# A change to a kernel

A Trainium2 kernel in raw Bass. Each change is traced through the code before it is run; then its result is given, and at the end why.

## The inputs

From the reference program:

~~~python
D_MODEL = 1024
BATCH = 1
SEQ = 256
DEPTH = 2
DEC_BATCH = 8
DEC_SEQ = 8
PAST_LEN = 2048
PAGE_SIZE = 128
N_EVEN = (DEPTH + 1) // 2
N_ODD = DEPTH // 2
NORM_EPS = 1e-6
MLA_HEADS = 8
MLA_NOPE = 64
MLA_ROPE = 32
MLA_V = 64
MLA_Q_RANK = 384
MLA_KV_RANK = 256
MLA_LAT = MLA_KV_RANK + MLA_ROPE
MLA_SCALE = (MLA_NOPE + MLA_ROPE) ** -0.5
ROPE_THETA = 10000.0
Q_BLOCK = 128
RWKV_HEADS = 8
RWKV_HEAD = 64
RWKV_DIM = RWKV_HEADS * RWKV_HEAD
RWKV_W_LORA = 64
RWKV_A_LORA = 64
RWKV_G_LORA = 128
RWKV_PROJ = 3 * RWKV_DIM + RWKV_W_LORA + RWKV_A_LORA + RWKV_G_LORA
RWKV_SPLITS = [RWKV_DIM, 2 * RWKV_DIM, 3 * RWKV_DIM, 3 * RWKV_DIM + RWKV_W_LORA, 3 * RWKV_DIM + RWKV_W_LORA + RWKV_A_LORA]
RWKV_LN_EPS = 64e-5
EVEN_IN = MLA_Q_RANK + MLA_LAT + RWKV_PROJ
EVEN_MIX = MLA_HEADS * MLA_V + RWKV_DIM
GLA_HEADS = 4
GLA_DK = 128
GLA_DV = 256
GLA_KDIM = GLA_HEADS * GLA_DK
GLA_VDIM = GLA_HEADS * GLA_DV
GLA_GATE_RANK = 16
GLA_GATE_NORM = 16.0
GLA_CHUNK = 64
D_FF = 2816
~~~

The reference program's inputs, by name, type and shape:

~~~text
x_prompt: float32 [1, 256, 1024]
x_sample: float32 [8, 8, 1024]
cache_mla: float32 [1, 160, 128, 288]
state_rwkv: float32 [1, 8, 8, 64, 64]
state_rwkv_shift: float32 [1, 8, 1792]
state_gla: float32 [1, 8, 4, 128, 256]
page_table: int32 [8, 16]
norm_mix_even: float32 [1, 1024]
norm_ffn_even: float32 [1, 1024]
w_in_even: float32 [1, 1024, 2464]
mla_q_norm: float32 [1, 384]
mla_kv_norm: float32 [1, 256]
mla_w_uq: float32 [1, 384, 768]
mla_w_uk: float32 [1, 256, 8, 64]
mla_w_uv: float32 [1, 256, 8, 64]
rwkv_mu: float32 [1, 1792]
rwkv_w0: float32 [1, 512]
rwkv_w2: float32 [1, 64, 512]
rwkv_a0: float32 [1, 512]
rwkv_a2: float32 [1, 64, 512]
rwkv_g2: float32 [1, 128, 512]
rwkv_k_k: float32 [1, 8, 64]
rwkv_k_a: float32 [1, 8, 64]
rwkv_r_k: float32 [1, 8, 64]
rwkv_ln_g: float32 [1, 8, 64]
rwkv_ln_b: float32 [1, 8, 64]
w_out_even: float32 [1, 1024, 1024]
ffn_w_gu_even: float32 [1, 1024, 5632]
ffn_w_down_even: float32 [1, 2816, 1024]
norm_mix_odd: float32 [1, 1024]
norm_ffn_odd: float32 [1, 1024]
w_in_odd: float32 [1, 1024, 3088]
gla_a2: float32 [1, 16, 512]
gla_ab: float32 [1, 512]
gla_norm: float32 [1, 4, 256]
w_out_odd: float32 [1, 1024, 1024]
moe_router: float32 [1, 1024, 8]
moe_w_gu: float32 [1, 8, 1024, 7168]
moe_w_down: float32 [1, 8, 3584, 1024]
final_norm: float32 [1024]
~~~

## The kernel

This version passes the check below. Parts that the changes do not touch are left out, as marked.

~~~python
from contextlib import ExitStack
import numpy as np
import concourse.bass as bass
from concourse import mybir
F32 = mybir.dt.float32
F32R = mybir.dt.float32r
I32 = mybir.dt.int32
ALU = mybir.AluOpType
ACT = mybir.ActivationFunctionType
AX_X = mybir.AxisListType.X
P = 128
D = 1024
DC = D // P
SEQ, NB, DS = 256, 8, 8
TOK = SEQ + NB * DS
TILES = [(0, P), (P, P), (2 * P, NB * DS)]
PAST, PAGE = 2048, 128
NPAGE = PAST // PAGE
H = 8
NOPE, ROPE, VD = 64, 32, 64
QR, KVR = 384, 256
LAT = KVR + ROPE
# ... lines 23 to 32 left out
DFF, DFE = 2816, 3584
# ... lines 34 to 105 left out
    cols, at, parts = {}, 0, []
# ... lines 107 to 114 left out
        self.sem, self.n = sem, 0
# ... lines 116 to 120 left out
def model(nc, A, O):
# ... lines 122 to 124 left out
    def sem(name):
        names[0] += 1
        layer_sems.append(nc.alloc_semaphore(f"{name}_{names[0]}"))
        return layer_sems[-1]
# ... lines 129 to 137 left out
    def sbuf(scope, name, shape, dt=F32):
        names[0] += 1
        return scope.enter_context(nc.sbuf_tensor(f"{name}_{names[0]}", shape, dt))
    with ctx:
        CC, _ = constants()
        consts = sbuf(ctx, "consts", [P, sum(n for _, n in CC.values())])
        def C(name, rows=P, lo=0, hi=None):
            at, n = CC[name]
            return consts[0:rows, at + lo:at + (n if hi is None else hi)]
# ... lines 147 to 182 left out
        at, r_ = 0, []
# ... lines 184 to 196 left out
        banks = ctx.enter_context(nc.psum_tensor("bank", [P, 8, 512], F32))
        ps = [banks[:, b, :] for b in range(8)]
        dve_order, act_order, pool_order, stored = (Signal(ctx.enter_context(nc.semaphore(x))) for x in (
            "dve_order", "act_order", "pool_order", "stored"))
        def dv(v, ins):
            done(v, ins, dve_order)
# ... lines 203 to 239 left out
        def rms_steps(name, src, chunks, gain, dst, width, eps=EPS, bank=7, scratch=None):
# ... lines 241 to 265 left out
        def projection(name, w_dram, pieces, outs, src, norm=None):
            NS, NSP, NBK = 4, 3, 8
            with ExitStack() as st:
# ... lines 269 to 273 left out
                landed = [sem(f"{name}_landed{i}") for i in range(NS)]
# ... lines 275 to 280 left out
                def shape(n):
# ... lines 282 to 288 left out
                with nc.Block() as block:
# ... lines 290 to 297 left out
                    def _(s):
                        if norm:
                            norm[2](s)
                        for i in range(len(pieces)):
                            if i >= NSP:
                                s.wait_ge(full, sum(o[0] <= i - NSP for o in outs))
                            s.wait_ge(landed[i % NS], 16 * (i // NS + 1))
# ... lines 305 to 341 left out
        with ExitStack() as ev:
# ... lines 343 to 348 left out
            with ExitStack() as ml:
# ... lines 350 to 353 left out
                table = sbuf(ml, "page_table", [1, NB * NPAGE], I32)
# ... lines 355 to 359 left out
                with ExitStack() as st:
                    NS, NSP, NBK = 4, 3, 6
# ... lines 362 to 374 left out
                    landed = [sem(f"proj_landed{i}") for i in range(NS)]
# ... lines 376 to 387 left out
                    with nc.Block() as block:
                        @block.sync
                        def _(sp):
                            w = A["w_in_even"][0].rearrange("(c p) n -> p c n", p=P)
                            def load_piece(i):
# ... lines 393 to 395 left out
                                sp.dma_start(piece_view(ring, i % NS, i), w[:, :, at:at + n]).then_inc(landed[i % NS], 16)
                            sp.dma_start(consts[:, 0:257], A["consts"][:, 0:257]).then_inc(ident_in, 16)
                            for t in range(2):
                                sp.dma_start(xtok[t], A["x_prompt"][0, t * P:(t + 1) * P, :]).then_inc(x_in[t], 16)
                            sp.dma_start(xtok[2][0:64, :], A["x_sample"].rearrange("b t d -> (b t) d")).then_inc(x_in[2], 16)
# ... lines 401 to 416 left out
                        def _(t):
                            t.wait_ge(ident_in, 16)
                            for g in range(6):
                                i, half = g // 2, g % 2
# ... lines 421 to 457 left out
                        def _(s):
# ... lines 459 to 463 left out
                            for g in range(0, 6, 2):
                                s.wait_ge(turned, g + 1)
                                i, half = g // 2, g % 2
# ... lines 467 to 471 left out
                            def split_hi(i):
                                if i >= NSP:
                                    s.wait_ge(full, sum(o[0] <= i - NSP for o in outs))
                                s.wait_ge(landed[i % NS], 16 * (i // NS + 1))
# ... lines 476 to 484 left out
                            for i in range(1, len(pieces)):
# ... lines 486 to 489 left out
                                if i == ROOT2_AT:
                                    s.wait_ge(sum2_full, 1)
                                    s.activation(rsq, ps[6][:, 0:TOK], ACT.Sqrt, bias=C("eps"), scale=1.0 / QR)
                                    s.activation(rskv, ps[7][:, 0:TOK], ACT.Sqrt, bias=C("eps"), scale=1.0 / KVR).then_inc(rt2_ready, 1)
                        @block.vector
                        def _(v):
                            for g in range(1, 6, 2):
                                v.wait_ge(turned, g + 1)
                                i, half = g // 2, g % 2
# ... lines 499 to 512 left out
                            def take(piece):
                                for n, (p_, _, width, dst) in enumerate(outs):
                                    if p_ == piece:
                                        v.wait_ge(full, n + 1)
                                        ins = v.tensor_tensor(dst, ps[n % NBK][0:width, 0:TOK], rstd[0:width, :], ALU.mult)
# ... lines 518 to 528 left out
                            for i in range(2, len(pieces)):
# ... lines 530 to 535 left out
                                for at, rs, dst, chunks, g in ((RSQ_AT, rsq, qcT, 3, "mla_q_norm"), (RSKV_AT, rskv, latT, 2, "mla_kv_norm")):
                                    if i == at:
                                        v.wait_ge(rt2_ready, 1)
                                        dv(v, v.reciprocal(rs, rs))
                                        for k in range(chunks):
                                            v.scalar_tensor_tensor(out=dst[:, k, :], in0=dst[:, k, :], scalar=V(g, k), in1=rs, op0=ALU.mult, op1=ALU.mult)
                            take(len(pieces) - 2)
                            take(len(pieces) - 1)
# ... lines 544 to 549 stand in the diff
                pgR = flat_hT[:, 2 * CB * NQ:2 * CB * NQ + 2 * NPAGE * ROPE].rearrange("p (b n r) -> p b n r", b=2, n=NPAGE)
                olS = mixT[:, 4:8, :].rearrange("p c t -> p (c t)")[:, 0:2 * H * 64].rearrange("p (c h q) -> p c h q", c=2, h=H)
                qsl = [qcT[:, :, :].rearrange("p c t -> p (c t)")[:, 0:512].rearrange("p (b q) -> p b q", b=NB), qhigh[:, :, :]]
                q_dram = nc.dram_tensor("q_rows_dram", [CB, 32, NB * NQ], F32).ap()
                q_in, q_in_pool = [sem(f"q_in_{x}") for x in ("first", "second")], [sem(f"q_in_pool_{x}") for x in ("even", "odd")]
# ... lines 555 to 587 stand in the diff
                         l_full, l_act, l_dve, lk_full, lk_ready, qp_ready) = (sem(x) for x in (
                             "ukt_full", "ukt_ready", "nope_full", "nope_ready", "rope_full", "rope_act", "rope_dve", "krope_full",
                             "krope_ready", "rot_full", "rot_free", "rot_cos", "qlat_full", "qlat_act", "qlat_dve", "latk_full", "latk_ready", "qp_ready"))
# ... lines 591 to 594 left out
                        top = sbuf(st, "prompt_max", [P, H, 2])
                        ntop = sbuf(st, "prompt_bias", [P, H, 2])
                        tot = sbuf(st, "prompt_sum", [P, H, 2])
                        inv = sbuf(st, "prompt_inv", [P, H, 2])
                        q_rope = sbuf(st, "q_rope", [ROPE, NB, NQ])
                        shifted = sbuf(st, "shifted", [P, TOK])
                        (p_score, p_top, p_exp, p_prob, p_turn, p_col, p_val, p_ol, p_uv, p_mix, q_turned, q_low, q_stored, table_ready, last_taken) = (
                            sem(x) for x in ("p_score", "p_top", "p_exp", "p_prob", "p_turn", "p_col", "p_val", "p_ol", "p_uv", "p_mix",
                                             "q_turned", "q_compact", "q_stored", "table_ready", "last_cols_taken"))
                        STEPS = H + 4
                        with nc.Block() as block:
                            @block.sync
# ... lines 607 to 613 stand in the diff
                                sp.wait_ge(q_low, 2)
                                for c in range(2):
                                    sp.dma_start(q_dram[4 * c:4 * c + 4].rearrange("c r q -> (c r) q"), qsl[c].rearrange("p b q -> p (b q)")).then_inc(q_stored, 16)
                                sp.wait_ge(q_turned, 2)
                                sp.dma_start(q_dram[CB - 1], q_rope[:, :, :].rearrange("p b q -> p (b q)")).then_inc(q_stored, 16)
# ... lines 619 to 624 stand in the diff
                                g.wait_ge(r_dve, 1)
                                po(g, g.tensor_tensor(qpT[:, :, :], qpe, C("cos").rearrange("p (o t) -> p o t", o=1).to_broadcast([P, 2, TOK]), ALU.mult))
                                g.wait_ge(rot_free, 2)
                                po(g, g.tensor_tensor(qpT[:, :, :], qpT[:, :, :], qsw, ALU.add))
                                g.sem_inc(qp_ready, 1)
                                g.wait_ge(l_act, H)
                                g.wait_ge(l_dve, H)
                                for c in range(2):
                                    g.tensor_copy(qsl[c].rearrange("p b (h t) -> p b h t", h=H),
                                                  qlT[:, c, :, SEQ:TOK].rearrange("p h (b t) -> p b h t", b=NB)).then_inc(q_low, 1)
                                po(g, g.memset(shifted[:, :], 0.0))
                                g.wait_ge(last_taken, 1)
                                for c in range(RT):
                                    po(g, g.tensor_tensor(shifted[:, 1:SEQ], rwT[:, c, 0:SEQ - 1], V("rwkv_mu", c).to_broadcast([P, SEQ - 1]), ALU.mult))
                                    po(g, g.tensor_tensor(shifted[:, SEQ:TOK].rearrange("p (b t) -> p b t", t=DS)[:, :, 1:DS],
                                                          rwT[:, c, SEQ:TOK].rearrange("p (b t) -> p b t", t=DS)[:, :, 0:DS - 1],
                                                          V("rwkv_mu", c).rearrange("p (o t) -> p o t", o=1).to_broadcast([P, NB, DS - 1]), ALU.mult))
# ... lines 642 to 644 left out
                            def _(t):
# ... lines 646 to 650 left out
                                for pr in range(4):
                                    for c in range(2):
                                        mm = t.transpose(ps[4 + pr // 2][:, (pr % 2) * KVR + c * P:(pr % 2) * KVR + (c + 1) * P],
# ... lines 654 to 661 left out
                                t.matmul(ps[5][:, 0:TOK], C("krot", ROPE), kpe[:, :], start=True, stop=True).then_inc(k_full, 1)
                                for i in range(2 * H):
# ... lines 664 to 668 left out
                                    t.matmul(ps[i % 4][:, 0:TOK], ukT[(h % 2) * 64:(h % 2) * 64 + 64, h // 2, c * P:(c + 1) * P],
                                             qnT[(h % 2) * 64:(h % 2) * 64 + 64, h // 2, :], start=True, stop=True).then_inc(l_full, 1)
# ... lines 671 to 676 left out
                                    if i == 11:
                                        t.wait_ge(kro_ready, 1)
                                        t.wait_ge(rot_free, 2)
                                        for i_, (lo, r) in enumerate(TILES):
                                            for c_ in range(2):
                                                t.transpose(ps[4 + i_][0:r, c_ * P:(c_ + 1) * P], latT[:, c_, lo:lo + r], C("ident"))
                                            t.transpose(ps[4 + i_][0:r, KVR:LAT], kroT[0:ROPE, lo:lo + r], C("ident", ROPE, 0, ROPE)).then_inc(lk_full, 1)
                                def scores(h):
                                    if h >= 3:
                                        t.wait_ge(p_exp, h - 2)
                                    for q0, k1, at in ((0, P, 0), (P, SEQ, P)):
                                        for c in range(3):
                                            rows = slice(ROPE * (h % 4), ROPE * (h % 4) + ROPE)
                                            if c < 2:
                                                t.matmul(ps[h % 3][:, at:at + k1], qlT[:, c, h, q0:q0 + P], latT[:, c, 0:k1], start=(c == 0), stop=False)
                                            else:
                                                mm = t.matmul(ps[h % 3][:, at:at + k1], qpT[rows, h // 4, q0:q0 + P], kroT[rows, 0:k1], start=False, stop=True,
                                                              tile_position=(ROPE * (h % 4), 0))
                                    mm.then_inc(p_score, 1)
# ... lines 696 to 723 left out
                                t.wait_ge(l_act, H)
                                t.wait_ge(l_dve, H)
# ... lines 726 to 742 left out
                            def _(s):
                                for i in range(4):
                                    s.wait_ge(n_full, i + 1)
                                    s.activation(qnT[:, i, :], ps[i][:, 0:TOK], ACT.Copy).then_inc(n_ready, 1)
                                s.wait_ge(r_full, 1)
                                s.activation(qpe[:, 0, :], ps[6][:, 0:TOK], ACT.Copy).then_inc(r_act, 1)
                                for i in range(0, 2 * H, 2):
                                    s.wait_ge(l_full, i + 1)
                                    s.activation(qlT[:, 0, i // 2, :], ps[i % 4][:, 0:TOK], ACT.Copy).then_inc(l_act, 1)
                                for i, (lo, r) in enumerate(TILES):
                                    s.wait_ge(lk_full, i + 1)
                                    s.activation(latK[0:r, i, :], ps[4 + i][0:r, 0:LAT], ACT.Copy).then_inc(lk_ready, 1)
# ... lines 755 to 774 left out
                            def _(v):
                                v.wait_ge(table_in.sem, 16)
                                v.tensor_scalar(table[:, :], table[:, :], 0, A["cache_mla"].shape[1] - 1, ALU.max, ALU.min).then_inc(table_ready, 1)
# ... lines 778 to 790 left out
                                for i in range(1, 2 * H, 2):
                                    v.wait_ge(l_full, i + 1)
                                    v.tensor_copy(qlT[:, 1, i // 2, :], ps[i % 4][:, 0:TOK]).then_inc(l_dve, 1)
# ... lines 794 to 798 left out
                                v.tensor_copy(q_rope[:, :, :].rearrange("p b (h t) -> p b h t", h=H),
                                              ps[7][0:ROPE, :].rearrange("p (h b t) -> p b h t", h=H, b=NB)).then_inc(q_turned, 1)
                                for h in range(STEPS + 1):
                                    if 0 <= h - 4 < H:
# ... lines 803 to 807 left out
                                    if h < H:
                                        v.wait_ge(p_score, h + 1)
# ... lines 810 to 815 left out
                                    if 0 <= h - 1 < H:
                                        o = h - 1
                                        v.wait_ge(p_exp, o + 1)
                                        dv(v, v.reciprocal(inv[:, o, :], tot[:, o, :]))
# ... lines 820 to 830 stand in the diff
                    prnew = mw[0:NQ, 3 * HALF * P + 2 * NQ:3 * HALF * P + 4 * NQ].rearrange("p (b q) -> p b q", b=2)
                    orow = mixT[:, 4:8, :].rearrange("p c t -> p (c t)")[:, 2 * H * 64:2 * H * 64 + KVR]
                    small = sbuf(st, "srows", [P, 8 + 2 + 8 * NB])
# ... lines 834 to 840 stand in the diff
                                         "other_max_full", "max_gap_ready", "part_ready", "part_total_ready", "both_totals_full", "weight_ready",
                                         "values_half", "values_full", "orow_ready", "orow_turned", "olat_ready", "newkeys_zeroed", "pages_turned", "ov_full"))
# ... lines 843 to 884 stand in the diff
                                t.wait_ge(ex_ready, b + 1)
                                t.wait_ge(pt_taken, 2 * b)
                                for i in range(HALF):
                                    mm = t.transpose(ps[4 + i // 4][:, (i % 4) * P:(i % 4 + 1) * P], Prow[:, i * P:(i + 1) * P], C("ident"))
                                    if i % 4 == 3:
                                        mm.then_inc(pt_full, 1)
                            def other_max(b):
# ... lines 892 to 895 left out
                                t.matmul(SMALL[:, 128:129], C("swap"), mrow[:, b:b + 1], start=True, stop=True).then_inc(other_full, 1)
                            def turn_new(b):
                                t.wait_ge(gap_ready, b + 1)
                                t.transpose(SMALL[0:NQ, 192:192 + NQ], pad[:, b % 2, :], C("ident", NQ, 0, NQ)).then_inc(new_full, 1)
                            def both_totals(b):
                                t.wait_ge(total_ready, b + 1)
                                t.wait_ge(new_taken, b + 1)
                                t.matmul(SMALL[:, 129:130], C("both"), total[:, b:b + 1], start=True, stop=True).then_inc(both_full, 1)
                            def values(b, quads):
                                t.wait_ge(pt_taken, 2 * b + quads + 1)
                                if quads == 0:
                                    t.wait_ge(o_ready, b)
# ... lines 908 to 914 stand in the diff
                                t.wait_ge(new_taken, b + 1)
                                t.matmul(VAL[0:64, 0:KVR], prnew[:, b % 2, :], latK[0:NQ, 2, 0:KVR], start=False, stop=True).then_inc(v_full, 1)
                            def turn_out(b):
                                t.wait_ge(o_ready, b + 1)
                                t.wait_ge(weight_ready, min(b + 2, NB))
                                t.wait_ge(ol_ready, b)
                                for c in range(2):
# ... lines 922 to 929 stand in the diff
                                turn_probs(b)
                                other_max(b)
# ... lines 932 to 950 left out
                            mm.then_inc(ov_full, 1)
                        @block.vector
# ... lines 953 to 966 stand in the diff
                            for b in range(NB):
                                turns(b + 2, (0, 1))
                                if b + 1 < NB:
                                    maximum(b + 1)
                                v.wait_ge(other_full, b + 1)
                                v.scalar_tensor_tensor(out=gap[:, b:b + 1], in0=SMALL[:, 128:129], scalar=mrow[:, b:b + 1], in1=mrow[:, b:b + 1],
                                                       op0=ALU.max, op1=ALU.subtract).then_inc(gap_ready, 1)
                                turns(b + 2, (2,))
                                v.wait_ge(part_ready, b + 1)
                                v.scalar_tensor_tensor(out=total[:, b:b + 1], in0=esum[:, b, 0:1], scalar=esum[:, b, 1:2], in1=part[:, b:b + 1],
                                                       op0=ALU.add, op1=ALU.mult).then_inc(total_ready, 1)
                                turns(b + 2, (3, 4))
                                v.wait_ge(both_full, b + 1)
                                dv(v, v.reciprocal(weight[:, b:b + 1], SMALL[:, 129:130]))
                                v.tensor_tensor(weight[:, b:b + 1], weight[:, b:b + 1], part[:, b:b + 1], ALU.mult).then_inc(weight_ready, 1)
                            v.wait_ge(ov_full, 1)
                            dv(v, v.tensor_copy(mixT[:, 0:4, SEQ:TOK], ps[4][:, 0:256].rearrange("p (g t) -> p g t", g=4)))
                        @block.scalar
                        def _(s):
                            def exponentials(b):
# ... lines 987 to 993 stand in the diff
                            def out_row(b):
                                s.wait_ge(weight_ready, b + 1)
                                s.wait_ge(v_full, b + 1)
                                s.activation(orow, VAL[:, 0:KVR], ACT.Copy, scale=weight[:, b:b + 1]).then_inc(o_ready, 1)
                            def out_cols(b):
                                s.wait_ge(ot_full, b + 1)
                                s.activation(olS[:, :, :, b * DS:(b + 1) * DS], SMALL[:, 0:2 * NQ].rearrange("p (c h q) -> p c h q", c=2, h=H), ACT.Copy)\
                                 .then_inc(ol_ready, 1)
                            exponentials(0)
                            for b in range(NB):
# ... lines 1004 to 1011 left out
                                s.activation(part[:, b:b + 1], gap[:, b:b + 1], ACT.Exp, scale=-SCALE).then_inc(part_ready, 1)
                                s.wait_ge(new_full, b + 1)
                                s.activation(prnew[:, b % 2, :], SMALL[0:NQ, 192:192 + NQ], ACT.Copy).then_inc(new_taken, 1)
# ... lines 1015 to 1021 left out
            with ExitStack() as rk:
# ... lines 1023 to 1032 left out
                with ExitStack() as st:
# ... lines 1034 to 1047 left out
                    (sh_full, lr_full, lr_ready, mixed, st_full, st_free, tg_ready, lo_full, lo_act, sq_ready,
                     kk_full, kk_var, kk_root, rn_ready, rx_ready, bc_full, kk_ready, ex_in, ex_out, bo_ready, bo_full, b_ready, k_ready, bks_ready, bonus_ready,
                     v_full, v_taken, row_full, row_act, ar_ready) = (sem(x) for x in (
# ... lines 1051 to 1069 left out
                    with nc.Block() as block:
# ... lines 1071 to 1083 left out
                        def _(v):
# ... lines 1085 to 1087 left out
                            v.tensor_tensor(rwT[:, :, SEQ:TOK:DS], rwT[:, :, SEQ:TOK:DS], shT[:, :, :], ALU.add).then_inc(mixed, 1)
# ... lines 1089 to 1187 left out
                        def _(s):
# ... lines 1189 to 1191 left out
                            for n in range(8):
                                s.wait_ge(lo_full, n + 1)
                                c = n % 4
                                dst, bias = (t3, "rwkv_w0") if n < 4 else (t5, "rwkv_a0")
                                s.activation(dst[:, c, :], ps[c][:, 0:TOK], ACT.Sigmoid, bias=V(bias, c)).then_inc(lo_act, 1)
# ... lines 1197 to 1199 left out
                            for i in range(3):
                                s.wait_ge(v_full, i + 1)
# ... lines 1202 to 1210 left out
                            s.activation(kF[:, :, :], t4, ACT.Exp, scale=HALF_E).then_inc(ex_out, 1)
                            s.activation(t3, t3, ACT.Exp, scale=-HALF_E).then_inc(ex_out, 1)
                            s.activation(bonus[:, :, :], t4, ACT.Exp, scale=-HALF_E).then_inc(ex_out, 1)
# ... lines 1214 to 1333 left out
                with ExitStack() as st:
# ... lines 1335 to 1358 left out
                    def four(bank, at):
# ... lines 1360 to 1574 left out
        with ExitStack() as od:
            FC, GU, KG, HALF = DFF // P, DFF // 256, DC // 2, 2048
# ... lines 1577 to 1606 left out
            with ExitStack() as st:
                NS, NSP = 4, 3
# ... lines 1609 to 1631 left out
                landed = [sem(f"landed{n}") for n in range(NS)]
# ... lines 1633 to 1641 left out
                def consumed(i):
                    if i < GU0:
                        return full, 2 * (i + 1)
                    if i < ODD0:
                        half = 0 if i < DN0 else dn[i - DN0][0]
# ... lines 1647 to 1659 left out
                with seam:
                    @block.sync
                    def _(sp):
# ... lines 1663 to 1668 left out
                        for i in range(PIECES):
# ... lines 1670 to 1679 left out
                            dst = ring[:, i % NS, 0:size(i)]
                            if i < GU0:
                                sp.dma_start(dst.rearrange("p (c n) -> p c n", c=DC), w_out[:, :, 256 * i:256 * (i + 1)]).then_inc(landed[i % NS], 16)
                            elif i < DN0:
                                g, half = divmod(i - GU0, 2)
# ... lines 1685 to 1687 left out
                            elif i < ODD0:
                                half, k, n = dn[i - DN0]
# ... lines 1690 to 1700 left out
                    def _(t):
# ... lines 1702 to 1739 left out
                        for i in range(GU0, DN0):
                            g, half = divmod(i - GU0, 2)
# ... lines 1742 to 1759 left out
                        for i in range(DN0, ODD0):
                            half, k0, n = dn[i - DN0]
# ... lines 1762 to 1775 left out
                        for n, (piece, at, width, tile, _) in enumerate(outs):
# ... lines 1777 to 1793 left out
                            if 0 <= wave < 4:
                                pair, quad = divmod(wave, 2)
# ... lines 1796 to 1910 left out
                    def _(v):
# ... lines 1912 to 1930 left out
                        def chain(wave):
                            pair, quad = divmod(wave, 2)
# ... lines 1933 to 2109 left out
            with ExitStack() as st:
                NS, NSP = 4, 3
# ... lines 2112 to 2125 left out
                landed = [sem(f"out_landed{n}") for n in range(NS)]
# ... lines 2127 to 2149 left out
                with nc.Block() as block:
                    @block.sync
                    def _(sp):
# ... lines 2153 to 2204 left out
                        for i, (lo, r) in enumerate(TILES):
                            sp.wait_ge(f_out, i + 1)
                            dst = (O["y_prompt"][0, lo:lo + r, :] if i < 2 else O["y_sample"].rearrange("b t d -> (b t) d"))
# ... lines 2208 to 2246 left out
                    def _(t):
# ... lines 2248 to 2332 left out
                        def rows(n):
# ... lines 2334 to 2764 left out
def kernel(**inputs):
# ... lines 2766 to 2768 left out
    arrays, A, O = {}, {}, {}
    for name, a in list(inputs.items()) + [("consts", constants()[1])]:
        a = np.ascontiguousarray(a)
        arrays[f"in_{name}"] = a
        A[name] = nc.dram_tensor(f"in_{name}", a.shape, mybir.dt.from_np(a.dtype), kind="ExternalInput").ap()
    for name, shape in _OUTS:
        O[name] = nc.dram_tensor(f"out_{name}", shape, F32, kind="ExternalOutput").ap()
# ... lines 2776 to 2778 left out
~~~

## The check

Each version is built for the chip and then run in the instruction-level simulator with its race detector on. The run must end, and the outputs must be finite and agree with the reference within bounds. A version can fail by a data race, a semaphore race, a deadlock, NaN or inf, wrong values, a read of memory that it has not written, or a refusal by the build. The simulator fills memory that was never written with NaN and refuses most reads of bytes that still belong to an earlier tile.

## Change 1, to the kernel above

~~~diff
--- before.py
+++ after.py
@@ -544,6 +544,7 @@
                 pages01 = sbuf(ml, "pages01", [P, 2, NPAGE, LAT])
                 pgT = sbuf(ml, "pgT", [P, 2, NPAGE, KVR])
                 page_in = [[sem(f"page_in{b}_{q}") for q in range(4)] for b in range(4)]
+                page_in_pool = [sem(f"page_in_pool{b}") for b in range(4)]
                 flat_hT = hT[:, :, :].rearrange("p c t -> p (c t)")
                 NQ, CB = H * DS, LAT // 32
                 qrep = flat_hT[:, 0:2 * CB * NQ].rearrange("p (b c q) -> p b c q", b=2, c=CB)
@@ -555,33 +556,42 @@
                 def load_queries(eng, b, landed):
                     for g in range(4):
                         eng.dma_start(qrep[32 * g:32 * g + 32, b % 2, :, :], q_dram[:, :, NQ * b:NQ * (b + 1)].rearrange("c r q -> r c q")).then_inc(landed, 16)
-                def page_rows(b, quads):
+                def page_rows(b, quads, engine=mybir.EngineType.SP):
                     rows = {}
                     for quad in quads:
                         at = b * NPAGE + 4 * quad
                         _, rows[quad] = nc.values_load_multi_w_load_instructions(
-                            table[0:1, at:at + 4], engines=(mybir.EngineType.SP,), min_val=0, max_val=A["cache_mla"].shape[1] - 1,
+                            table[0:1, at:at + 4], engines=(engine,), min_val=0, max_val=A["cache_mla"].shape[1] - 1,
                             skip_runtime_bounds_check_because="VectorE has clamped the table to the pool")
                     return rows
-                def load_pages(sp, b, dst, rows):
+                HALF = NPAGE // 2
+                def load_pages(eng, b, rows, landed=None):
                     for quad in rows:
                         for n in range(4):
-                            sp.dma_start(dst[:, 4 * quad + n, :], A["cache_mla"][0, bass.ds(rows[quad][n], 1)].rearrange("o p c -> (o p) c"))\
-                              .then_inc(page_in[b % 4][quad], 16)
-                QUADS, NT = (0, 2, 1, 3), 5
-                def turn(v, b, pages, e):
-                    quad = QUADS[min(e, 3)]
-                    v.wait_ge(page_in[b % 4][quad], 64 * (b // 4 + 1))
-                    if e < 4:
-                        four = slice(4 * quad, 4 * quad + 4)
-                        return v.transpose(pgT[:, b % 2, four, :], pages[:, four, 0:KVR])
-                    return v.transpose(pgR[:, b % 2, :, :], pages[:, :, KVR:LAT])
+                            eng.dma_start(pages[b % 4][quad // 2][:, 4 * (quad % 2) + n, :], A["cache_mla"][0, bass.ds(rows[quad][n], 1)].rearrange("o p c -> (o p) c"))\
+                               .then_inc(landed or page_in[b % 4][quad], 16)
+                QUADS, NT = (0, 2, 1, 3), 6
+                TURNS = ((0, False), (2, False), (1, False), (1, True), (3, False), (3, True))
+                def turn(v, b, e):
+                    quad, rope = TURNS[e]
+                    if quad == 3 and b >= 4:
+                        v.wait_ge(page_in_pool[b % 4], 64)
+                    else:
+                        v.wait_ge(page_in[b % 4][quad], 64 * (b // 4 + 1))
+                    half = pages[b % 4][quad // 2]
+                    if rope:
+                        return v.transpose(pgR[:, b % 2, HALF * (quad // 2):HALF * (quad // 2) + HALF, :], half[:, :, KVR:LAT])
+                    return v.transpose(pgT[:, b % 2, 4 * quad:4 * quad + 4, :], half[:, 4 * (quad % 2):4 * (quad % 2) + 4, 0:KVR])
                 with ExitStack() as qs:
-                    qlT = sbuf(qs, "qlT", [P, 2, H, TOK])
-                    qpT = sbuf(qs, "qpT", [P, 2, TOK])
+                    qlT = sbuf(ml, "qlT", [P, 2, H, TOK])
+                    pages3 = sbuf(ml, "pages3_low", [P, HALF, LAT])
+                    pages = [[pages01[:, b, 0:HALF, :], pages01[:, b, HALF:NPAGE, :]] for b in range(2)]
+                    pages += [[qlT[:, c, :, 0:LAT] for c in range(2)], [pages3[:, :, :], None]]
                     with ExitStack() as st:
-                        qnT = sbuf(st, "qnT", [P, 4, TOK])
-                        ukT = sbuf(st, "ukT", [P, 4, KVR])
+                        qpT = sbuf(st, "qpT", [P, 2, TOK])
+                        flat3 = pages3[:, :, :].rearrange("p n c -> p (n c)")
+                        qnT = flat3[:, 0:4 * TOK].rearrange("p (c t) -> p c t", c=4)
+                        ukT = flat3[:, 4 * TOK:4 * TOK + 4 * KVR].rearrange("p (a k) -> p a k", a=4)
                         ksw = sbuf(st, "ksw", [P, TOK])
                         qpe, qsw = hT[:, 0:2, :], mixT[:, 0:2, :]
                         (ukt_full, ukt_ready, n_full, n_ready, r_full, r_act, r_dve, k_full, kro_ready, rot_full, rot_free, cos_ready,
@@ -607,7 +617,7 @@
                             def _(sp):
                                 sp.wait_ge(table_ready, 1)
                                 for b in range(2):
-                                    load_pages(sp, b, pages01[:, b], page_rows(b, QUADS))
+                                    load_pages(sp, b, page_rows(b, QUADS))
                                 sp.wait_ge(lk_ready, 3)
                                 store(sp, O["new_mla_prompt"][0, 0].rearrange("(t p) c -> p t c", p=P), latK[:, 0:2, :])
                                 store(sp, O["new_mla_sample"][0].rearrange("b t c -> (b t) c"), latK[0:64, 2, :])
@@ -619,6 +629,14 @@
                                 sp.wait_ge(q_stored, 48)
                                 for b in range(2):
                                     load_queries(sp, b, q_in[b])
+                                sp.wait_ge(l_full, 2 * H)
+                                load_pages(sp, 3, page_rows(3, (0, 1)))
+                                low = page_rows(2, (0, 2))
+                                sp.wait_ge(p_score, H // 2)
+                                load_pages(sp, 2, low)
+                                high = page_rows(2, (1, 3))
+                                sp.wait_ge(p_score, H)
+                                load_pages(sp, 2, high)
                             @block.gpsimd
                             def _(g):
                                 g.wait_ge(r_act, 1)
@@ -820,11 +838,11 @@
                                         v.tensor_scalar(prow[:, o % NPR, 0:P], prow[:, o % NPR, 0:P], inv[:, o, 0:1], None, ALU.mult)
                                         v.tensor_scalar(prow[:, o % NPR, P:384], prow[:, o % NPR, P:384], inv[:, o, 1:2], None, ALU.mult).then_inc(p_prob, 1)
                                     if h < 2 * NT:
-                                        turn(v, h // NT, pages01[:, h // NT], h % NT)
+                                        turn(v, h // NT, h % NT)
                 with ExitStack() as st:
-                    pages23 = sbuf(st, "pages23", [P, 2, NPAGE, LAT])
-                    pages = [pages01[:, 0], pages01[:, 1], pages23[:, 0], pages23[:, 1]]
-                    HALF = NPAGE // 2
+                    pages3_high = sbuf(st, "pages3_high", [P, HALF, LAT])
+                    pages[3][1] = pages3_high[:, :, :]
+                    NEW_AT = 272
                     Prow = mw[:, 0:HALF * P]
                     pad = mw[0:NQ, HALF * P:HALF * P + 2 * NQ].rearrange("p (b k) -> p b k", b=2)
                     pr = mw[:, HALF * P + 2 * NQ:3 * HALF * P + 2 * NQ].rearrange("p (b i q) -> p b i q", b=2, i=HALF)
@@ -834,7 +852,7 @@
                     snew, mx2 = small[0:NQ, 0:8], small[:, 8:10]
                     mrow, bias, gap, part, total, weight = (small[:, 10 + NB * n:10 + NB * (n + 1)] for n in range(6))
                     esum = small[:, 10 + 6 * NB:10 + 8 * NB].rearrange("p (b o) -> p b o", o=2)
-                    BIG, SMALL, VAL = banks[:, 0:4, 0:256], ps[6], ps[7]
+                    SCORE, SMALL, VAL = [banks[:, 0:4, 256 * n:256 * n + 256] for n in range(2)], ps[6], ps[7]
                     (s_full, mx_ready, ex_ready, pt_full, pt_taken, new_full, new_taken, other_full, gap_ready, part_ready, total_ready, both_full, weight_ready,
                      v_half, v_full, o_ready, ot_full, ol_ready, zeroed, pg_turned, ov_full) = (
                         sem(x) for x in ("sscore_full", "smax_ready", "sexp_ready", "probs_turned", "probs_taken", "newprobs_turned", "newprobs_taken",
@@ -843,42 +861,48 @@
                     with nc.Block() as block:
                         @block.sync
                         def _(sp):
-                            for b in range(2, NB):
-                                rows = page_rows(b, QUADS)
-                                if b >= 4:
-                                    sp.wait_ge(v_half, b - 3)
-                                load_pages(sp, b, pages[b % 4], {q: rows[q] for q in QUADS[0:2]})
-                                if b >= 4:
-                                    sp.wait_ge(v_full, b - 3)
-                                load_pages(sp, b, pages[b % 4], {q: rows[q] for q in QUADS[2:4]})
+                            load_pages(sp, 3, page_rows(3, (2, 3)))
+                            for b in range(4, NB):
+                                rows = page_rows(b, (0, 2, 1))
+                                sp.wait_ge(v_half, b - 3)
+                                load_pages(sp, b, {q: rows[q] for q in (0, 2)})
+                                sp.wait_ge(v_full, b - 3)
+                                load_pages(sp, b, {1: rows[1]})
                             sp.wait_ge(stored.sem, stored.n)
                         @block.gpsimd
                         def _(g):
+                            g.memset(pad[:, 0, :], 0.0).then_inc(zeroed, 1)
                             for b in range(NB):
-                                if b >= 2:
-                                    g.wait_ge(new_full, b - 1)
-                                g.memset(pad[:, b % 2, :], 0.0).then_inc(zeroed, 1)
+                                if b + 1 < NB:
+                                    if b:
+                                        g.wait_ge(new_full, b)
+                                    g.memset(pad[:, (b + 1) % 2, :], 0.0).then_inc(zeroed, 1)
                                 if b + 2 < NB:
                                     g.wait_ge(s_full, b + 1)
                                     load_queries(g, b + 2, q_in_pool[b % 2])
+                                if 4 <= b + 3 < NB:
+                                    rows = page_rows(b + 3, (3,), mybir.EngineType.Pool)
+                                    g.wait_ge(v_full, b)
+                                    load_pages(g, b + 3, rows, page_in_pool[(b + 3) % 4])
                         @block.tensor
                         def _(t):
                             def scores(b):
                                 t.wait_ge(q_in[b] if b < 2 else q_in_pool[b % 2], 64 * max(b // 2, 1))
                                 if b >= 2:
                                     t.wait_ge(pg_turned, NT * (b - 1))
-                                t.wait_ge(ex_ready, b)
+                                if b >= 2:
+                                    t.wait_ge(ex_ready, b - 1)
                                 for c in range(CB):
                                     for half in range(2):
                                         few = slice(HALF * half, HALF * half + HALF)
                                         for k in range(4):
                                             rows = slice(32 * k, 32 * k + 32)
                                             keys = pgT[rows, b % 2, few, 32 * c:32 * c + 32] if c < CB - 1 else pgR[rows, b % 2, few, :]
-                                            t.matmul(ps[k][64 * half:64 * half + 64, 0:256].rearrange("p (i r) -> p i r", i=HALF), qrep[rows, b % 2, c, :], keys,
+                                            t.matmul(SCORE[b % 2][64 * half:64 * half + 64, k, :].rearrange("p (i r) -> p i r", i=HALF), qrep[rows, b % 2, c, :], keys,
                                                      start=(c == 0), stop=(c == CB - 1), tile_position=(32 * k, 64 * half))
                                 new = slice(SEQ + b * DS, SEQ + (b + 1) * DS)
                                 for c in range(3):
-                                    mm = t.matmul(ps[0][0:64, 256:256 + DS], qsl[c][:, b, :] if c < 2 else qrep[0:ROPE, b % 2, CB - 1, :],
+                                    mm = t.matmul(SMALL[0:64, NEW_AT + DS * (b % 2):NEW_AT + DS * (b % 2) + DS], qsl[c][:, b, :] if c < 2 else qrep[0:ROPE, b % 2, CB - 1, :],
                                                   latT[:, c, new] if c < 2 else kroT[0:ROPE, new], start=(c == 0), stop=(c == 2))
                                 mm.then_inc(s_full, 1)
                             def turn_probs(b):
@@ -908,7 +932,7 @@
                                 for i in range(4 * quads, 4 * quads + 4):
                                     for half in range(2):
                                         mm = t.matmul(VAL[64 * half:64 * half + 64, 0:KVR], pr[:, b % 2, i, NQ * half:NQ * half + NQ],
-                                                      pages[b % 4][:, HALF * half + i, 0:KVR], start=(i == 0), stop=(half == 1 and i == HALF - 1))
+                                                      pages[b % 4][half][:, i, 0:KVR], start=(i == 0), stop=(half == 1 and i == HALF - 1))
                                 if quads == 0:
                                     mm.then_inc(v_half, 1)
                             def new_values(b):
@@ -922,8 +946,9 @@
                                     mm = t.matmul(SMALL[:, NQ * c:NQ * c + NQ], orow[:, c * P:(c + 1) * P], C("both")[:, 0:NQ], start=True, stop=True)
                                 mm.then_inc(ot_full, 1)
                             scores(0)
+                            scores(1)
                             for b in range(NB):
-                                if b + 1 < NB:
+                                if 1 <= b < NB - 1:
                                     scores(b + 1)
                                 if b >= 2:
                                     turn_out(b - 2)
@@ -953,14 +978,14 @@
                         def _(v):
                             def maximum(b):
                                 v.wait_ge(s_full, b + 1)
-                                v.tensor_reduce(mx2[:, 0:1], BIG, mybir.AxisListType.XY, ALU.max)
-                                dv(v, v.tensor_tensor(snew, ps[0][0:64, 256:256 + DS], C("own", NQ), ALU.add))
+                                v.tensor_reduce(mx2[:, 0:1], SCORE[b % 2], mybir.AxisListType.XY, ALU.max)
+                                dv(v, v.tensor_tensor(snew, SMALL[0:64, NEW_AT + DS * (b % 2):NEW_AT + DS * (b % 2) + DS], C("own", NQ), ALU.add))
                                 dv(v, v.tensor_reduce(mx2[0:NQ, 1:2], snew, AX_X, ALU.max))
                                 dv(v, v.tensor_reduce(mrow[:, b:b + 1], mx2, AX_X, ALU.max))
                                 v.tensor_scalar(bias[:, b:b + 1], mrow[:, b:b + 1], -SCALE, None, ALU.mult).then_inc(mx_ready, 1)
                             def turns(b, es):
                                 for e in es if b < NB else ():
-                                    turn(v, b, pages[b % 4], e).then_inc(pg_turned, 1)
+                                    turn(v, b, e).then_inc(pg_turned, 1)
                             v.memset(mx2[:, 1:2], -3.0e38)
                             dv(v, v.memset(esum[:, :, :], 0.0))
                             maximum(0)
@@ -987,7 +1012,7 @@
                                 s.wait_ge(mx_ready, b + 1)
                                 s.wait_ge(pt_full, 2 * b)
                                 s.wait_ge(zeroed, b + 1)
-                                s.activation(Prow.rearrange("p (i k r) -> p k i r", i=HALF, k=4), BIG.rearrange("p k (i r) -> p k i r", i=HALF), ACT.Exp,
+                                s.activation(Prow.rearrange("p (i k r) -> p k i r", i=HALF, k=4), SCORE[b % 2].rearrange("p k (i r) -> p k i r", i=HALF), ACT.Exp,
                                              bias=bias[:, b:b + 1], scale=SCALE, accum_out=esum[:, b, 0:1])
                                 s.activation(pad[:, b % 2, b * DS:(b + 1) * DS], snew, ACT.Exp, bias=bias[0:NQ, b:b + 1], scale=SCALE,
                                              accum_out=esum[0:NQ, b, 1:2]).then_inc(ex_ready, 1)
~~~

### Trace

1. Hunks in diff order.
 - Four `page_in_pool` semaphores are added.
 - `page_rows` takes an engine. `load_pages` writes `pages[b % 4][quad // 2]`. `NT` goes from 5 to 6, and `TURNS` splits the `pgR` transpose in two.
 - `qlT` moves to `ml`. `pages3` is new and holds `qnT` and `ukT`. Batch 2's pages live in `qlT`, and `qpT` moves to `st`.
 - SP in the first block prefetches batch 3 quads 0 and 1, then batch 2.
 - `turn` calls in the prompt block lose an argument.
 - `pages3_high` and `NEW_AT` are new. `BIG` becomes `SCORE[0..1]`, two column halves of banks 0 to 3.
 - SP and Pool loads in the second block are rearranged.
 - `scores` waits `ex_ready, b - 1`. New-key scores move to bank 6. `values` indexes `[half][:, i]`. `scores(1)` is issued right after `scores(0)`.
 - `maximum`, `turns` and `exponentials` follow the new names.

2. Do the aliases in `pages3` fit? One partition holds 8*288 = 2304 floats. `qnT` takes 4*320 = 1280 and `ukT` takes 4*256 = 1024, which sum to 2304. The last readers are the 16 matmuls that increment `l_full`. SP waits `l_full, 2 * H` before it loads batch 3 quads 0 and 1 there. This closes.

3. Is `qlT` free when batch 2 arrives? `qlT[:, c, :, 0:LAT]` is [P, 8, 288]. Quads 0 and 2 cover head rows 0 to 3 of c = 0 and 1. SP waits `p_score, H // 2` = 4, so heads 0 to 3 have been scored, and the Trainium skill's TensorE page has matmuls completing in program order. Quads 1 and 3 wait for 8. Columns 256:288 are also read by the Pool copies into `qsl`, and SP has already passed `q_low, 2`. All visible readers are covered.

4. Page semaphore counts. For b = 2, 3 each quad gets 64 against a wait of 64*(0+1). For b = 6, quads 0, 2 and 1 reach 128 against 128. Quad 3 for b = 4..7 uses `page_in_pool[b % 4]`, once each, 64 against 64. SP and Pool never share one. Pool issues batch b+3 after `v_full, b`, so for batch 4 (b = 1) it waits for `v_full` 1, when batch 0's slot is free. This closes.

5. Are split rope transposes correct for batches 0 and 1? Events 3 and 5 read halves whose quads (0, 1) and (2, 3) were waited for by the same engine's earlier events. `h < 2 * NT` is h < 12, and the loop runs h = 0..12, so all twelve turns happen.

6. Are six turns issued for b >= 2? The second block's loop lies outside the hunks and still reads `turns(b + 2, (0, 1))`, `turns(b + 2, (2,))`, `turns(b + 2, (3, 4))`. That is five events. Event 5, `(3, True)`, never runs, so the upper half of `pgR` stays stale and `pg_turned` gains 5 per batch.

7. Run the counts. `scores(b)` waits `NT * (b - 1)`. In iteration j the DVE has made 5j + 2 increments before `maximum(j + 1)`, which waits `s_full, j + 2` and so needs `scores(j + 1)`, which needs 6j.
 - j = 1: 7 against 6, passes.
 - j = 2: 12 against 12, passes.
 - j = 3: 17 against 18. `maximum(4)` waits for `s_full` 5, `scores(4)` waits for `pg_turned` 18, and the 18th turn is queued behind `maximum(4)`.
 This is a certain cycle if the run gets there.

8. What happens before that on banks 0 to 3? `SCORE[0]` is `banks[:, 0:4, 0:256]` and `SCORE[1]` is `banks[:, 0:4, 256:512]`. The bytes are disjoint, but the four banks and all quadrants are the same. PE issues `scores(0)` and then `scores(1)`. For b = 1 the only wait is `q_in[1], 64`, because both guards now need `b >= 2`. The old wait `ex_ready, b` put `scores(1)` after `exponentials(0)`.

9. Is the DVE read of `SCORE[0]` ordered against `scores(1)` writing? `maximum(0)` waits `s_full, 1`, raised at the end of `scores(0)`, and then reduces banks 0 to 3. At that moment PE starts 72 score matmuls into the same banks. Nothing makes PE wait for `mx_ready` or `ex_ready`. ACT's `exponentials(0)` then reads the same banks, also unordered with `scores(1)`. The Trainium skill's PSUM page says a TensorE write with a Vector or Scalar access in the same bank and quadrant collides even at disjoint columns, and raises an error instead of stalling.

10. Could a later guard cover this? `scores(2)` waits `ex_ready, 1`, which orders it after batch 0's exponentials but not after `maximum(1)` or `exponentials(1)` on the other half. The overlap therefore repeats every batch.

11. Does bank 6 have the same hazard? `scores(b + 1)` writes `SMALL[0:64, 272 + ...]` with no wait for the DVE reads of `SMALL[:, 128:129]` or `[:, 129:130]`. `maximum(b)` reads column 272 or 280 while PE may write the other slot. The unchanged `both_totals` waits `new_taken, b + 1`, although its matmul touches only column 129, and `turn_out` waits for `weight_ready`. Neither wait has a byte-level purpose there. They keep engines apart by bank, and the new accesses lack such a wait.

12. Pool zeroing: `pad[:, (b+1) % 2, :]` waits `new_full, b`, which means slot (b-1) % 2 was transposed. This closes.

13. Ranking. At least two faults follow from printed lines. The unordered sharing of banks 0 to 3 begins with `scores(1)` against `maximum(0)`, at the start of the second block. The `pg_turned` shortfall, 17 against 18, stops the run only at `scores(4)`. The check counts a bank conflict as a data race, so that should be reported first. Should the detector look only at bytes, this conflict would not show. Stale rope keys for b >= 2 would come after both.

Verdict before the run: it fails with a data race (chance of passing: 3 in 100).

### Result

The version failed with a data race.

~~~text
PsumBankConflict: PSUM bank conflict (core 0): DVE READ(bank) and the earlier PE WRITE(bank) both use PSUM bank 0, partitions 0-31, and nothing orders them: the earlier instruction is PE instruction #785 and engine DVE is only synchronized with PE instructions through #776.
Prior Instruction I-2605 :  PE Matmult out=[dt.float32@bank_set+256:[[4096, 64], [1, 256]]] in=[dt.float32@pgT_76_set+4128:[[8192, 32], [256, 8], [1, 32]], dt.float32@hT_25_set+640:[[2560, 32], [1, 64]]] start_tensor_calc=False stop_tensor_calc=False tile_size=(32, 64) tile_position=(0, 0) 
Current Instruction I-3507 : DVE TensorReduce wait:S[sscore_full_146]>=1 out=[dt.float32@srows_145_set+8:[[74, 128], [1, 1]]] in=[dt.float32@bank_set:[[4096, 128], [512, 4], [1, 256]]] op=AluOpType.max axis=AxisListType.XY 
~~~

## Trying a fix

Steps 8 and 9 found this: PE #785, I-2605, writes `scores(1)` at `bank_set+256`, while I-3507 waits only for `sscore_full_146` 1 and reads bank 0; synchronization ends at #776. Restoring `ex_ready, b` also protects single-buffered `snew`. The same slip in bank 6 and step 6's missing turn are mended.

~~~diff
--- before.py
+++ after.py
@@ -843,5 +843,4 @@
                     pages3_high = sbuf(st, "pages3_high", [P, HALF, LAT])
                     pages[3][1] = pages3_high[:, :, :]
-                    NEW_AT = 272
                     Prow = mw[:, 0:HALF * P]
                     pad = mw[0:NQ, HALF * P:HALF * P + 2 * NQ].rearrange("p (b k) -> p b k", b=2)
@@ -891,6 +890,5 @@
                                 if b >= 2:
                                     t.wait_ge(pg_turned, NT * (b - 1))
-                                if b >= 2:
-                                    t.wait_ge(ex_ready, b - 1)
+                                t.wait_ge(ex_ready, b)
                                 for c in range(CB):
                                     for half in range(2):
@@ -903,5 +901,5 @@
                                 new = slice(SEQ + b * DS, SEQ + (b + 1) * DS)
                                 for c in range(3):
-                                    mm = t.matmul(SMALL[0:64, NEW_AT + DS * (b % 2):NEW_AT + DS * (b % 2) + DS], qsl[c][:, b, :] if c < 2 else qrep[0:ROPE, b % 2, CB - 1, :],
+                                    mm = t.matmul(SCORE[1 - b % 2][0:64, 0, 0:DS], qsl[c][:, b, :] if c < 2 else qrep[0:ROPE, b % 2, CB - 1, :],
                                                   latT[:, c, new] if c < 2 else kroT[0:ROPE, new], start=(c == 0), stop=(c == 2))
                                 mm.then_inc(s_full, 1)
@@ -980,5 +978,5 @@
                                 v.wait_ge(s_full, b + 1)
                                 v.tensor_reduce(mx2[:, 0:1], SCORE[b % 2], mybir.AxisListType.XY, ALU.max)
-                                dv(v, v.tensor_tensor(snew, SMALL[0:64, NEW_AT + DS * (b % 2):NEW_AT + DS * (b % 2) + DS], C("own", NQ), ALU.add))
+                                dv(v, v.tensor_tensor(snew, SCORE[1 - b % 2][0:64, 0, 0:DS], C("own", NQ), ALU.add))
                                 dv(v, v.tensor_reduce(mx2[0:NQ, 1:2], snew, AX_X, ALU.max))
                                 dv(v, v.tensor_reduce(mrow[:, b:b + 1], mx2, AX_X, ALU.max))
@@ -1001,5 +999,5 @@
                                 v.scalar_tensor_tensor(out=total[:, b:b + 1], in0=esum[:, b, 0:1], scalar=esum[:, b, 1:2], in1=part[:, b:b + 1],
                                                        op0=ALU.add, op1=ALU.mult).then_inc(total_ready, 1)
-                                turns(b + 2, (3, 4))
+                                turns(b + 2, (3, 4, 5))
                                 v.wait_ge(both_full, b + 1)
                                 dv(v, v.reciprocal(weight[:, b:b + 1], SMALL[:, 129:130]))
~~~

`scores(b)` now follows `exponentials(b - 1)`, so banks 0 to 3 and `snew` are free. New-key scores use the idle half of bank 0, whose old values have been read, and leave bank 6 as in the passing kernel. Six turns per batch match `NT`. The page prefetch and Pool loads stay. The remaining risk is a left-out line's order against the new Pool waits, or an unseen reader of `qlT`; both look closed from the printed lines. Chance of passing: 82 in 100.

The patched version passed the check.

The patched version passed in the simulator; it was not run on a chip. The patch cures the fault: `scores(b)` again follows both readers of batch b - 1. It gives up the overlap of the two score sets, so the halves of `SCORE` now buy none, but keeps the page prefetch and the Pool loads. The moved new-key scores and the sixth turn were not tested alone, so no run shows whether either hunk was needed for the pass. The printed lines show no other place to mend.

## Why change 1 failed

The rule goes by bank and quadrant, not by byte; it stands in the message and on the Trainium skill's PSUM page. Where the two accesses overlap in time, a chip would end with error 1004 and the read would mostly get wrong data (not run). Before the change `t.wait_ge(ex_ready, b)` protected these lines: its count follows `exponentials(b - 1)`, which waits for `mx_ready`, so both readers had finished.

The trace in hindsight. The forecast was right. Steps 8 and 9 decided it and named the reported pair; 9 * 2 * 4 = 72 score matmuls is correct.

Step 10 is false about `maximum(1)`: `scores(2)` also waits `pg_turned` >= 6, and the DVE makes only five increments in iteration 0, so the sixth comes in iteration 1, after `maximum(1)`. The same count orders `scores(3)` after `maximum(2)`. On banks 0 to 3 the printed lines therefore leave, between `scores` and the Vector reads, only `maximum(0)` beside `scores(1)` unordered, not an overlap in every batch. Whether `exponentials(1)` is ordered before `scores(2)` depends on left-out lines.

Step 7's counts recount as 5j + 2 against 6j: 7/6, 12/12, 17/18. That deadlock was not reached in the failing version. The patched version lacks it, since it issues `(3, 4, 5)`, six turns per batch.

The result settles the doubt in step 13: the checker goes by bank, not byte. Step 11 is too broad about `scores`: from `scores(2)` on, the same `pg_turned` wait follows the DVE's earlier reads of bank 6. It misses another pair there: from b = 2 on, `turn_out(b - 2)` writes bank 6 and nothing in its printed waits orders it with the new-key read in `maximum(b + 1)`. No run reached the hazards on bank 6; the patched version moves the new-key scores to the idle half of bank 0. The pass agrees with steps 2 to 5 and 12, in the simulator only.

To carry over. When a change double-buffers PSUM by column halves and relaxes the producer's wait, check ordering by bank and quadrant against every Vector and Scalar reader of the other half. When a per-batch event count changes, recount the issuing calls outside the edited lines.
